# A change to a kernel

A Trainium2 kernel in Tile for eight cores. Each change is traced through the code before it is run; then its result is given, and at the end why.

## The inputs

From the reference program:

~~~python
D_MODEL = 2048
BATCH = 1
SEQ = 512
DEPTH = 1
D_MIX = D_MODEL
NSA_WIDTH = D_MIX // 2
NSA_HEAD_DIM = 64
NSA_HEADS = NSA_WIDTH // NSA_HEAD_DIM
NSA_KV_HEADS = 4
NSA_GROUP = NSA_HEADS // NSA_KV_HEADS
NSA_KV_WIDTH = NSA_KV_HEADS * NSA_HEAD_DIM
CMP_BLOCK = 32
CMP_STRIDE = 16
CMP_HIDDEN = 4 * NSA_HEAD_DIM
SEL_BLOCK = 64
SEL_TOP = 8
SEL_BONUS = 1.0e4
WINDOW = 512
Q_BLOCK = 128
HGRN_WIDTH = D_MIX - NSA_WIDTH
HGRN_HEAD_DIM = 128
HGRN_HEADS = HGRN_WIDTH // HGRN_HEAD_DIM
HGRN_CHUNK = 64
EPS = 1e-6
NEG_INF = -1e30
IN_SPLITS = [NSA_WIDTH] + [NSA_KV_WIDTH] * 6 + [3 * NSA_HEADS, NSA_WIDTH] + [HGRN_WIDTH] * 4
D_IN = sum(IN_SPLITS)
kernel_name = "hymba_nsa_hgrn2_layer"
_drawn_inputs = setup_float32
def setup_float32(seed: int = 0) -> dict:
    key = jax.random.key(0)
    ks = jax.random.split(key, 16)
    nrm = lambda k, shape, s: jax.random.normal(k, shape, dtype=jnp.float32) * s
    gain = lambda k, shape: 1.0 + nrm(k, shape, 0.02)
    return {
        "x": nrm(ks[0], (BATCH, SEQ, D_MODEL), 1.0),
        "norm_in": gain(ks[1], (DEPTH, D_MODEL)),
        "w_in": nrm(ks[2], (DEPTH, D_MODEL, D_IN), D_MODEL ** -0.5),
        "cmp_pe_k": nrm(ks[3], (DEPTH, CMP_BLOCK, NSA_HEAD_DIM), 0.1),
        "cmp_w1_k": nrm(ks[4], (DEPTH, CMP_BLOCK * NSA_HEAD_DIM, CMP_HIDDEN), (CMP_BLOCK * NSA_HEAD_DIM) ** -0.5),
        "cmp_w2_k": nrm(ks[5], (DEPTH, CMP_HIDDEN, NSA_HEAD_DIM), CMP_HIDDEN ** -0.5),
        "cmp_pe_v": nrm(ks[6], (DEPTH, CMP_BLOCK, NSA_HEAD_DIM), 0.1),
        "cmp_w1_v": nrm(ks[7], (DEPTH, CMP_BLOCK * NSA_HEAD_DIM, CMP_HIDDEN), (CMP_BLOCK * NSA_HEAD_DIM) ** -0.5),
        "cmp_w2_v": nrm(ks[8], (DEPTH, CMP_HIDDEN, NSA_HEAD_DIM), CMP_HIDDEN ** -0.5),
        "lower_bounds": nrm(ks[9], (DEPTH + 1, HGRN_WIDTH), 0.1),
        "nsa_out_norm": gain(ks[10], (DEPTH, NSA_WIDTH)),
        "hgrn_out_norm": gain(ks[11], (DEPTH, HGRN_WIDTH)),
        "w_out": nrm(ks[12], (DEPTH, D_MIX, D_MODEL), D_MIX ** -0.5),
        "final_norm": gain(ks[13], (D_MODEL,)),
    }
def setup_float32(seed=0):
    import zlib
    import numpy as np
    out = dict(_drawn_inputs(seed))
    spreads = {}
    factors = {'norm_in': 2.769,
     'cmp_pe_k': 8.0,
     'nsa_out_norm': 32.608,
     'hgrn_out_norm': 31.459,
     'final_norm': 7.692,
     'cmp_pe_v': 4.57}
    for name, (base, spread) in spreads.items():
        noise = np.random.default_rng([zlib.crc32(name.encode()), seed]).standard_normal(out[name].shape)
        drawn = base * np.exp(spread * noise) if base else spread * noise
        out[name] = __import__('jax').numpy.asarray(drawn.astype(out[name].dtype))
    for name, factor in factors.items():
        out[name] = (out[name] * factor).astype(out[name].dtype)
    return out
def setup_inputs():
    return {k: jnp.asarray(v).astype(jnp.bfloat16) for k, v in setup_float32(0).items()}
~~~

## The kernel

This version passes the check below.

~~~python
import numpy as np
import ml_dtypes
import concourse.bass as bass
from concourse import mybir
BF = mybir.dt.bfloat16
F32 = mybir.dt.float32
ACT = mybir.ActivationFunctionType
ALU = mybir.AluOpType
AX = mybir.AxisListType
S = 512
D = 2048
NT = 4
NK = 16
NEG = -1e30
EPS = 1e-6
def input_shard_spec():
    return {}
def _consts():
    p = np.arange(128)[:, None]
    f = np.arange(128)[None, :]
    ident = (p == f).astype(np.float32)
    m1 = np.where(f > p, NEG, 0.0)
    m2 = np.where(p > f, NEG, 0.0)
    mc1 = np.full((128, NT, 32), NEG)
    n = np.arange(32)
    for i in range(NT):
        t = 128 * i + np.arange(128)
        ok = (16 * n[None, :] + 31 <= t[:, None]) & (n[None, :] < 31)
        mc1[:, i, :] = np.where(ok, 0.0, NEG)
    mc2 = np.full((128, 512), NEG)
    t = np.arange(512)
    for nn in range(31):
        mc2[nn] = np.where(t >= 16 * nn + 31, 0.0, NEG)
    hm = np.zeros((128, 8, 128))
    for l in range(7):
        L = 1 << l
        same = (p // (2 * L)) == (f // (2 * L))
        hm[:, l, :] = same & ((p % (2 * L)) < L) & ((f % (2 * L)) >= L)
    hm[:, 7, :] = ident
    c = np.concatenate([m1, m2, mc1.reshape(128, -1), mc2, hm.reshape(128, -1)], axis=1)
    return ident.astype(ml_dtypes.bfloat16), c.astype(ml_dtypes.bfloat16)
def _augc():
    pos = np.zeros((8, 512 * 2 + 128), np.float32)
    s = np.arange(512) - 256.0
    for b in range(2):
        a = pos[:, 512 * b:512 * (b + 1)]
        a[0] = s
        a[1] = s
        a[2 + 2 * b] = 1.0
        a[3 + 2 * b] = 1.0
    a = pos[:, 1024:]
    ce = 16.0 * np.arange(31) + 31 - 256
    a[0, :31] = ce
    a[1, :31] = ce
    a[6, :31] = 1.0
    a[7, :31] = 1.0
    return pos.astype(ml_dtypes.bfloat16)
def _slopes():
    s = (2.0 ** (-8.0 * np.arange(1, 17) / 16)).astype(np.float32)
    hi = s.astype(ml_dtypes.bfloat16)
    lo = (s - hi.astype(np.float32)).astype(ml_dtypes.bfloat16)
    out = np.zeros((8, NT, 2, 32), ml_dtypes.bfloat16)
    for c in range(8):
        for h in range(2):
            out[c, :, h, 0] = hi[2 * c + h]
            out[c, :, h, 1] = lo[2 * c + h]
    return out.reshape(8, NT * 64)
def kernel(tc, ins, outs):
    nc = tc.nc
    pid = nc.sync.partition_id()
    grp = pid // 2
    apid = nc.scalar.partition_id()
    sp = nc.sync
    aq = nc.scalar
    w_in = ins["w_in"][0]
    GRP = [list(range(8))]
    idn, cpk = _consts()
    idram = nc.inline_tensor(idn, name="ipack")
    cdram = nc.inline_tensor(cpk, name="cpack")
    adram = nc.inline_tensor(_augc(), name="apack")
    sdram = nc.inline_tensor(_slopes(), name="spack")
    with tc.sbuf_pool(name="sb", bufs=1) as sb, tc.sbuf_pool(name="wk", bufs=3) as wk, \
            tc.psum_pool(name="ps", bufs=1) as ps:
        NB = {"mm": 3, "st": 2, "ob": 2, "pm": 1}
        def bank(tag="mm", dt=F32):
            return ps.tile([128, 512 if dt == F32 else 1024], dt, name=tag, tag=tag, bufs=NB[tag])
        mhalf = sb.tile([128, 8], F32, name="mhalf")
        nc.gpsimd.memset(mhalf[:], -0.5)
        def rpow(dst, src):
            nc.gpsimd.tensor_tensor(dst, src, mhalf[:, 0:src.shape[1]], op=ALU.pow)
        identt = sb.tile([128, 128], BF, name="identt")
        ident = identt[:]
        sp.dma_start(out=ident, in_=idram[:, :])
        rows = sb.tile([128, 128], BF, name="rows")
        nc.vector.memset(rows[:], 0.0)
        grow = sb.tile([128, 128], BF, name="grow")
        nc.vector.memset(grow[:], 0.0)
        sp.dma_start(out=grow[0:16, :], in_=ins["norm_in"][0].rearrange("(k p) -> k p", p=128))
        aq.dma_start(out=rows[32:48, :], in_=ins["cmp_pe_k"][0].rearrange("(j h) d -> j (h d)", h=2))
        aq.dma_start(out=rows[64:80, :], in_=ins["cmp_pe_v"][0].rearrange("(j h) d -> j (h d)", h=2))
        aq.dma_start(out=rows[96:98, :], in_=ins["lower_bounds"][:, bass.ds(apid * 128, 128)])
        aq.dma_start(out=rows[98:99, :], in_=ins["nsa_out_norm"][:, bass.ds(apid * 128, 128)])
        aq.dma_start(out=rows[99:100, :], in_=ins["hgrn_out_norm"][:, bass.ds(apid * 128, 128)])
        xtt = sb.tile([128, NT * 8 * 258], BF, name="xtt", tag="xt")
        xt = xtt[:, 0:NT * D].rearrange("p (i d) -> p i d", i=NT)
        x2 = ins["x"][0].rearrange("(i p) d -> p i d", p=128)
        def wload(tile, c0, off, n):
            sp.dma_start(out=tile[:, :, c0:c0 + n],
                         in_=w_in[:, bass.ds(off, n)].rearrange("(k p) c -> p k c", p=128))
        wT1 = sb.tile([128, NK, 128], BF, name="wT1")
        wT2 = sb.tile([128, NK, 128], BF, name="wT2")
        wT3 = sb.tile([128, NK, 128], BF, name="wT3")
        wT4 = sb.tile([128, NK, 128], BF, name="wT4")
        wT5 = sb.tile([128, NK, 128], BF, name="wT5")
        wN1 = sb.tile([128, NK, 262], BF, name="wN1")
        wN2 = sb.tile([128, NK, 256], BF, name="wN2")
        for i in range(2):
            sp.dma_start(out=xt[:, i, :], in_=x2[:, i, :])
        wload(wT5, 0, pid * 128 + 4656, 128)
        for i in range(2, NT):
            sp.dma_start(out=xt[:, i, :], in_=x2[:, i, :])
        wload(wT4, 0, pid * 128 + 3632, 128)
        wload(wT2, 0, grp * 64 + 1536, 64)
        wload(wT2, 64, grp * 64 + 2048, 64)
        wload(wT3, 0, pid * 128, 128)
        maug = sb.tile([128, NT, 64], BF, name="maug")
        sp.dma_start(out=maug[:].rearrange("p i c -> p (i c)"), in_=sdram[bass.ds(pid, 1), :].to_broadcast([128, NT * 64]))
        maug4 = maug[:].rearrange("p i (h c) -> p i h c", h=2)
        kaug = [sb.tile([128, 512], BF, name=f"kaug{b}") for b in range(2)]
        kcaug = sb.tile([128, 128], BF, name="kcaug")
        nc.gpsimd.memset(kcaug[0:64, :], 0.0)
        sp.dma_start(out=kaug[0][64:72, :], in_=adram[:, 0:512])
        sp.dma_start(out=kaug[1][64:72, :], in_=adram[:, 512:1024])
        sp.dma_start(out=kcaug[64:72, :], in_=adram[:, 1024:1152])
        wload(wT1, 0, grp * 64 + 1024, 64)
        wload(wT1, 64, grp * 64 + 1280, 64)
        cp = sb.tile([128, 128 * 2 + 128 + 512 + 1024], BF, name="cp")
        sp.dma_start(out=cp[:], in_=cdram[:, :])
        m1 = cp[:, 0:128]
        m2 = cp[:, 128:256]
        mc1 = cp[:, 256:384].rearrange("p (i n) -> p i n", i=NT)
        mc2 = cp[:, 384:896]
        hm = cp[:, 896:1920].rearrange("p (l t) -> p l t", l=8)
        wload(wN1, 0, grp * 64 + 1792, 64)
        wload(wN1, 64, grp * 64 + 2304, 64)
        wload(wN1, 128, pid * 6 + 2560, 6)
        wload(wN1, 134, pid * 128 + 2608, 128)
        w1 = sb.tile([128, 2, NK, 256], BF, name="w1", tag="w1")
        sp.dma_start(out=w1[:, 0], in_=ins["cmp_w1_k"][0].rearrange("(k p) c -> p k c", p=128))
        sp.dma_start(out=w1[:, 1], in_=ins["cmp_w1_v"][0].rearrange("(k p) c -> p k c", p=128))
        w2 = sb.tile([128, 2, 128], BF, name="w2")
        sp.dma_start(out=w2[:, :, 0:64], in_=ins["cmp_w2_k"][0].rearrange("(k p) c -> p k c", p=128))
        sp.dma_start(out=w2[:, :, 64:128], in_=ins["cmp_w2_v"][0].rearrange("(k p) c -> p k c", p=128))
        wload(wN2, 0, pid * 128 + 5680, 128)
        wload(wN2, 128, pid * 128 + 6704, 128)
        wo = sb.tile([128, NK, 256], BF, name="wo")
        wod = ins["w_out"][0].rearrange("(a r p) c -> p r a c", a=2, p=128)
        wo4 = wo[:].rearrange("p (r a) c -> p r a c", a=2)
        for a in range(2):
            sp.dma_start(out=wo4[:, :, a, :], in_=wod[:, :, a, bass.ds(pid * 256, 256)])
        xres = sb.tile([128, NT, 256], BF, name="xres")
        sp.dma_start(out=xres[:], in_=x2[:, :, bass.ds(pid * 256, 256)])
        fbc = sb.tile([128, 256], BF, name="fbc")
        sp.dma_start(out=fbc[:], in_=ins["final_norm"][None, bass.ds(pid * 256, 256)].to_broadcast([128, 256]))
        pg = bank("ob", BF)
        nc.tensor.transpose(pg[:, 0:128], grow[:], ident)
        gcol = sb.tile([128, 16, 1], F32, name="gcol")
        nc.vector.tensor_copy(gcol[:, :, 0], pg[:, 0:16])
        pr = bank("pm", BF)
        nc.tensor.transpose(pr[:, 0:128], rows[:], ident)
        cols = sb.tile([128, 128], BF, name="cols")
        nc.vector.tensor_copy(cols[:], pr[:, 0:128])
        dl = sb.tile([128, 1], F32, name="dl")
        nc.vector.tensor_tensor(dl[:], cols[:, 96:97], cols[:, 97:98], op=ALU.subtract)
        ogn = sb.tile([128, 2], F32, name="ogn")
        nc.vector.tensor_copy(ogn[:], cols[:, 98:100])
        thl = sb.tile([128, 1], F32, name="thl")
        nc.scalar.activation(thl[:], dl[:], ACT.Tanh, scale=0.5)
        fB = sb.tile([128, 1], F32, name="fB")
        fA = sb.tile([128, 1], F32, name="fA")
        fnB = sb.tile([128, 1], F32, name="fnB")
        nc.vector.tensor_scalar(fB[:], thl[:], -0.25, 0.25, op0=ALU.mult, op1=ALU.add)
        nc.vector.tensor_scalar(fA[:], fB[:], -1.0, 1.0, op0=ALU.mult, op1=ALU.add)
        nc.vector.tensor_scalar(fnB[:], fB[:], -1.0, None, op0=ALU.mult)
        hT = sb.tile([128, NK, S], BF, name="hT", tag="hT")
        bf_ = bank()
        ss2 = sb.tile([128, NT, 2], F32, name="ss2")
        def transpose_x(i):
            ti = slice(i * 128, (i + 1) * 128)
            for g in range(2):
                pt = bank("st" if g else "mm", BF)
                for k in range(8):
                    kk = 8 * g + k
                    nc.tensor.transpose(pt[:, k * 128:(k + 1) * 128], xt[:, i, kk * 128:(kk + 1) * 128], ident)
                nd = 4 if g else 8
                nc.vector.tensor_tensor(hT[:, 8 * g:8 * g + nd, ti], pt[:, 0:nd * 128].rearrange("p (k t) -> p k t", t=128),
                                        gcol[:, 8 * g:8 * g + nd, :].to_broadcast([128, nd, 128]), op=ALU.mult)
                for k in range(nd, 8):
                    nc.scalar.activation(hT[:, 8 * g + k, ti], pt[:, k * 128:(k + 1) * 128], ACT.Copy,
                                         scale=gcol[:, 8 * g + k, :])
        def squares(i):
            for g in range(2):
                jk = wk.tile([128, 1024], BF, name="junk", tag="junk", bufs=2)
                xs = xt[:, i, g * 1024:(g + 1) * 1024]
                if i < 3:
                    nc.scalar.activation(jk[:], xs, ACT.Square, accum_out=ss2[:, i, g:g + 1])
                else:
                    nc.vector.scalar_tensor_tensor(jk[:], xs, 1.0, xs, op0=ALU.mult, op1=ALU.mult,
                                                   accum_out=ss2[:, i, g:g + 1])
        def first(i):
            ti = slice(i * 128, (i + 1) * 128)
            for k in range(NK):
                nc.tensor.matmul(bf_[:, ti], lhsT=wT5[:, k, :], rhs=hT[:, k, ti], start=(k == 0), stop=(k == NK - 1))
        ss = sb.tile([128, NT], F32, name="ss")
        rstd = sb.tile([128, NT], F32, name="rstd")
        nrA = sb.tile([128, NT, 3], F32, name="nrA")
        hrstd = sb.tile([128, NT], F32, name="hrstd")
        rh = sb.tile([128, 2, NT], BF, name="rh")
        rbc = sb.tile([128, S], F32, name="rbc")
        def statistics():
            nc.vector.tensor_tensor(ss[:], ss2[:, :, 0], ss2[:, :, 1], op=ALU.add)
            nc.vector.tensor_scalar(rstd[:], ss[:], 1.0 / D, EPS, op0=ALU.mult, op1=ALU.add)
            for q, w in enumerate((4.0 / 64, 4.0 / 128, 4.0 * EPS)):
                nc.vector.tensor_scalar(nrA[:, :, q], rstd[:], w, None, op0=ALU.mult)
            rpow(rstd[:], rstd[:])
            nc.vector.tensor_scalar(hrstd[:], rstd[:], 0.5, None, op0=ALU.mult)
            nc.vector.tensor_copy(rh[:, 0, :], rstd[:])
            nc.vector.tensor_tensor(rh[:, 1, :], rstd[:], rh[:, 0, :], op=ALU.subtract)
        def broadcast_rstd():
            rb = bank("pm")
            for i in range(NT):
                for q in range(2):
                    nc.tensor.matmul(rb[:, i * 128:(i + 1) * 128], lhsT=rh[:, q, i:i + 1].to_broadcast([128, 128]),
                                     rhs=ident, start=(q == 0), stop=(q == 1))
            nc.vector.tensor_copy(rbc[:], rb[:])
        def projT(w, evac):
            b = bank()
            for k in range(NK):
                nc.tensor.matmul(b[:], lhsT=w[:, k, :], rhs=hT[:, k, :], start=(k == 0), stop=(k == NK - 1))
                if k % 4 == 3 and k < NK - 1:
                    yield
            evac(b)
            yield
        Ks, Qs = [], []
        for l in range(9):
            kb = sb.tile([128, S], BF, name=f"kb{l}")
            qb = sb.tile([128, S], BF, name=f"qb{l}")
            if 0 < l < 7:
                nc.gpsimd.memset(kb[:], 0.0)
            if l < 7:
                nc.gpsimd.memset(qb[:], 0.0)
            Ks.append(kb)
            Qs.append(qb)
        fz = sb.tile([128, S], F32, name="fz")
        th = sb.tile([128, S], F32, name="th")
        ff = sb.tile([128, S], F32, name="ff")
        KS = sb.tile([128, S], F32, name="KS")
        qh = sb.tile([128, S], F32, name="qh")
        QP = sb.tile([128, S], F32, name="QP")
        qhb = sb.tile([128, S], BF, name="qhb")
        def evac_f():
            nc.vector.tensor_tensor(fz[:], bf_[:], rbc[:], op=ALU.mult)
            nc.scalar.activation(th[:], fz[:], ACT.Tanh, scale=0.5)
            nc.vector.tensor_scalar(ff[:], th[:], fB[:], fA[:], op0=ALU.mult, op1=ALU.add)
            nc.gpsimd.tensor_scalar(KS[:], th[:], fnB[:], fB[:], op0=ALU.mult, op1=ALU.add)
        def evac_q(b):
            nc.vector.tensor_tensor(qh[:], b[:], rbc[:], op=ALU.mult)
            nc.vector.tensor_tensor(QP[:], qh[:], ff[:], op=ALU.mult)
            nc.scalar.activation(qhb[:], qh[:], ACT.Copy)
            doubling()
        def evac_k(b):
            for a in range(2):
                nc.vector.tensor_tensor(kaug[a][0:64, :], b[64 * a:64 * a + 64, :], rbc[64 * a:64 * a + 64, :], op=ALU.mult)
        qaug = [sb.tile([128, S], BF, name=f"qaug{h}") for h in range(2)]
        def evac_qa(b):
            for h in range(2):
                nc.vector.scalar_tensor_tensor(qaug[h][0:64, :], b[64 * h:64 * h + 64, :], 0.125,
                                               rbc[64 * h:64 * h + 64, :], op0=ALU.mult, op1=ALU.mult)
        def augrows(nr):
            pm = bank("pm", BF)
            for i in range(NT):
                nc.tensor.transpose(pm[0:64, i * 128:(i + 1) * 128], maug[:, i, :], ident)
            for h in range(2):
                nc.vector.tensor_copy(qaug[h][64:64 + nr, :], pm[32 * h:32 * h + nr, 0:512])
        kcv = [sb.tile([128, S], BF, name=f"kcv{b}") for b in range(2)]
        def evac_c(b):
            for a in range(2):
                src = b[64 * a:64 * a + 64, :]
                nc.vector.tensor_tensor(kcv[a][0:64, :], src, rbc[64 * a:64 * a + 64, :], op=ALU.mult)
                nc.gpsimd.tensor_copy(kcv[a][64:128, 0:511], kcv[a][0:64, 1:512])
        def doubling():
            T = ff
            for l in range(9):
                L = 1 << l
                nb = S // (2 * L)
                q3 = QP[:].rearrange("p (b h t) -> p b h t", h=2, t=L)
                k3 = KS[:].rearrange("p (b h t) -> p b h t", h=2, t=L)
                qd = Qs[l][:].rearrange("p (b h t) -> p b h t", h=2, t=L)
                kd = Ks[l][:].rearrange("p (b h t) -> p b h t", h=2, t=L)
                nc.scalar.activation(qd[:, :, 1, :], q3[:, :, 1, :], ACT.Copy)
                if l == 0:
                    nc.scalar.activation(Ks[0][:], KS[:], ACT.Copy)
                else:
                    nc.scalar.activation(kd[:, :, 0, :], k3[:, :, 0, :], ACT.Copy)
                if l == 8:
                    break
                t3 = T[:, 0:2 * nb].rearrange("p (b h) -> p b h", h=2)
                nc.vector.tensor_tensor(q3[:, :, 1, :], q3[:, :, 1, :], t3[:, :, 0:1].to_broadcast([128, nb, L]), op=ALU.mult)
                nc.gpsimd.tensor_tensor(k3[:, :, 0, :], k3[:, :, 0, :], t3[:, :, 1:2].to_broadcast([128, nb, L]), op=ALU.mult)
                T2 = sb.tile([128, nb], F32, name=f"T{l}")
                nc.vector.tensor_tensor(T2[:], t3[:, :, 0], t3[:, :, 1], op=ALU.mult)
                T = T2
        nm = sb.tile([128, NT, 2, 3], F32, name="nm")
        def rowmax(i, h, a):
            ti = slice(i * 128, (i + 1) * 128)
            n = (i + 1) * 128
            lg = bank("st")
            nc.tensor.matmul(lg[:, 0:n], lhsT=qaug[h][0:66, ti], rhs=kaug[a][0:66, 0:n], start=True, stop=False)
            nc.tensor.matmul(lg[:, i * 128:n], lhsT=ident, rhs=m1, start=False, stop=True)
            nc.vector.tensor_reduce(nm[:, i, h, a:a + 1], lg[:, 0:n], axis=AX.X, op=ALU.max)
        A7, A8, AM = {}, {}, {}
        def cross7(c):
            bk = bank("st")
            nc.tensor.matmul(bk[:, 0:128], lhsT=Ks[7][:, (c - 1) * 128:c * 128], rhs=Qs[7][:, c * 128:(c + 1) * 128], start=True, stop=True)
            A7[c] = sb.tile([128, 128], BF, name=f"a7{c}")
            nc.scalar.activation(A7[c][:], bk[:, 0:128], ACT.Copy)
        def cross8(s):
            bk = bank("st")
            nc.tensor.matmul(bk[:, 0:256], lhsT=Ks[8][:, s * 128:(s + 1) * 128], rhs=Qs[8][:, 256:512], start=True, stop=True)
            A8[s] = sb.tile([128, 256], BF, name=f"a8{s}")
            nc.scalar.activation(A8[s][:], bk[:, 0:256], ACT.Copy)
        def within(c, g):
            cs = slice(c * 128, (c + 1) * 128)
            if g == 0:
                AM[c] = sb.tile([128, 8, 128], BF, name=f"am{c}")
            bk = bank("st")
            for l4 in range(4):
                l = g * 4 + l4
                kk = Ks[0] if l == 7 else Ks[l]
                qq = qhb if l == 7 else Qs[l]
                nc.tensor.matmul(bk[:, l4 * 128:(l4 + 1) * 128], lhsT=kk[:, cs], rhs=qq[:, cs], start=True, stop=True)
            nc.vector.tensor_tensor(AM[c][:, g * 4:(g + 1) * 4, :], bk[:].rearrange("p (l t) -> p l t", l=4),
                                    hm[:, g * 4:(g + 1) * 4, :], op=ALU.mult)
        hids = []
        def compress(a, hh):
            if not hids:
                hids.append(bank("ob"))
            hid = hids[0]
            o = (a * 2 + hh) * 32
            for j in range(NK):
                nc.tensor.matmul(hid[:, o:o + 31], lhsT=w1[:, a, j, hh * 128:(hh + 1) * 128],
                                 rhs=kcv[a][:, 2 * j:2 * j + 481:16], start=(j == 0), stop=(j == NK - 1))
            for j in range(NK):
                nc.tensor.matmul(hid[:, o + 31:o + 32], lhsT=w1[:, a, j, hh * 128:(hh + 1) * 128],
                                 rhs=cols[:, 32 + 32 * a + j:32 + 32 * a + j + 1], start=(j == 0), stop=(j == NK - 1))
        def gelu():
            hb = sb.tile([128, 4, 1], F32, name="hb")
            hid3 = hids[0][:, 0:128].rearrange("p (a n) -> p a n", a=4)
            nc.vector.tensor_copy(hb[:], hid3[:, :, 31:32])
            u = sb.tile([128, 4, 31], F32, name="u")
            nc.vector.tensor_tensor(u[:], hid3[:, :, 0:31], hb[:].to_broadcast([128, 4, 31]), op=ALU.add)
            u2 = sb.tile([128, 4, 31], F32, name="u2")
            nc.vector.tensor_tensor(u2[:], u[:], u[:], op=ALU.mult)
            nc.vector.tensor_scalar(u2[:], u2[:], 0.044715, 1.0, op0=ALU.mult, op1=ALU.add)
            nc.vector.tensor_tensor(u2[:], u2[:], u[:], op=ALU.mult)
            nc.scalar.activation(u2[:], u2[:], ACT.Tanh, scale=0.7978845608028654)
            nc.vector.scalar_tensor_tensor(ge[:, :, 0:31], u2[:], 1.0, u[:], op0=ALU.add, op1=ALU.mult)
        ge = sb.tile([128, 4, 128], BF, name="ge")
        nc.gpsimd.memset(ge[:], 0.0)
        vcaug = sb.tile([128, 65], BF, name="vcaug")
        def kvcompressed():
            kcp = bank("pm")
            for hh in range(2):
                nc.tensor.matmul(kcp[:, 0:31], lhsT=w2[:, hh, :], rhs=ge[:, hh, 0:31], start=(hh == 0), stop=(hh == 1))
            nc.vector.tensor_scalar(kcaug[0:64, 0:31], kcp[0:64, 0:31], 0.5, None, op0=ALU.mult)
            vcp = bank("pm")
            for hh in range(2):
                nc.tensor.matmul(vcp[:, 0:64], lhsT=ge[:, 2 + hh, :], rhs=w2[:, hh, 64:128], start=(hh == 0), stop=(hh == 1))
            nc.vector.tensor_scalar(vcaug[:, 0:64], vcp[:, 0:64], 0.5, None, op0=ALU.mult)
            nc.gpsimd.memset(vcaug[:, 64:65], 1.0)
        vaug = [sb.tile([128, NT, 65], BF, name=f"vaug{a}") for a in range(2)]
        for a in range(2):
            nc.gpsimd.memset(vaug[a][:, :, 64:65], 1.0)
        sza = sb.tile([128, NT, 128], F32, name="sza")
        gt = sb.tile([128, NT, 6], F32, name="gt")
        szh = sb.tile([128, NT, 128], F32, name="szh")
        vh = sb.tile([128, NT, 128], BF, name="vh")
        def silu(dst, src, i):
            tz = wk.tile([128, 128], F32, name="tz", tag="tz")
            nc.scalar.activation(tz[:], src, ACT.Tanh, scale=hrstd[:, i:i + 1])
            nc.vector.scalar_tensor_tensor(dst, tz[:], 1.0, src, op0=ALU.add, op1=ALU.mult)
        def rowmax_c():
            lgc = bank("st")
            for i in range(NT):
                for h in range(2):
                    o = (i * 2 + h) * 32
                    nc.tensor.matmul(lgc[:, o:o + 32], lhsT=qaug[h][0:66, i * 128:(i + 1) * 128], rhs=kcaug[0:66, 0:32],
                                     start=True, stop=False)
                    nc.tensor.matmul(lgc[:, o:o + 32], lhsT=ident, rhs=mc1[:, i, :], start=False, stop=True)
            nc.vector.tensor_reduce(nm[:, :, :, 2], lgc[:, 0:256].rearrange("p (a n) -> p a n", n=32), axis=AX.X, op=ALU.max)
            nc.vector.tensor_scalar(nm[:, :, :, 2], nm[:, :, :, 2], -1e28, None, op0=ALU.max)
            nm2 = nm[:].rearrange("p i h b -> p (i h) b")
            mv = maug[:].rearrange("p i (h c) -> p (i h) c", h=2)[:, :, 2:8].rearrange("p a (b c) -> p a b c", c=2)
            nc.vector.tensor_scalar(mv[:, :, :, 0], nm2, -1.0, None, op0=ALU.mult)
            tm = sb.tile([128, 8, 3], F32, name="tm")
            nc.vector.scalar_tensor_tensor(tm[:], nm2, -1.0, mv[:, :, :, 0], op0=ALU.mult, op1=ALU.subtract)
            nc.vector.tensor_copy(mv[:, :, :, 1], tm[:])
        def natural1(i):
            b = bank()
            for k in range(NK):
                nc.tensor.matmul(b[:, 0:262], lhsT=hT[:, k, i * 128:(i + 1) * 128], rhs=wN1[:, k, :],
                                 start=(k == 0), stop=(k == NK - 1))
                if k % 4 == 3 and k < NK - 1:
                    yield
            for a in range(2):
                nc.scalar.activation(vaug[a][:, i, 0:64], b[:, 64 * a:64 * a + 64], ACT.Copy, scale=rstd[:, i:i + 1])
            nc.scalar.activation(gt[:, i, :], b[:, 128:134], ACT.Tanh, scale=hrstd[:, i:i + 1])
            nc.vector.tensor_scalar(gt[:, i, :], gt[:, i, :], 0.5, 0.5, op0=ALU.mult, op1=ALU.add)
            silu(sza[:, i, :], b[:, 134:262], i)
            yield
        mixT = [sb.tile([128, 2, 128], BF, name=f"mixT{i}") for i in range(NT)]
        mall = sb.tile([128, NT, 8, 256], BF, name="mall", tag="w1")
        yall = sb.tile([128, NT, 8, 258], BF, name="yall", tag="xt")
        out2 = outs[0][0].rearrange("(i p) d -> p i d", p=128)
        mxs = {}
        def natural2(i):
            b = bank()
            for k in range(NK):
                nc.tensor.matmul(b[:, 0:256], lhsT=hT[:, k, i * 128:(i + 1) * 128], rhs=wN2[:, k, :],
                                 start=(k == 0), stop=(k == NK - 1))
                if k % 4 == 3 and k < NK - 1:
                    yield
            nc.scalar.activation(vh[:, i, :], b[:, 0:128], ACT.Copy, scale=rstd[:, i:i + 1])
            silu(szh[:, i, :], b[:, 128:256], i)
            yield
        def normscale(ss_, i, q):
            n = ss_.shape[1]
            st = wk.tile([128, 2], F32, name="st", tag="st")
            nc.vector.tensor_scalar(st[:, 0:n], ss_, nrA[:, i, q:q + 1], nrA[:, i, 2:3], op0=ALU.mult, op1=ALU.add)
            rpow(st[:, 0:n], st[:, 0:n])
            return st
        def hgrn(c):
            ob = bank("ob")
            mms = [(AM[c][:, l, :], vh[:, c, :]) for l in range(8)]
            if c in A7:
                mms.append((A7[c][:], vh[:, c - 1, :]))
            if c >= 2:
                for s in range(2):
                    mms.append((A8[s][:, (c - 2) * 128:(c - 1) * 128], vh[:, s, :]))
            for q, (l_, r_) in enumerate(mms):
                nc.tensor.matmul(ob[:, 0:128], lhsT=l_, rhs=r_, start=(q == 0), stop=(q == len(mms) - 1))
            sq = wk.tile([128, 128], F32, name="sq", tag="sq")
            s1 = wk.tile([128, 1], F32, name="s1", tag="s1")
            nc.scalar.activation(sq[:], ob[:, 0:128], ACT.Square, accum_out=s1[:])
            oz = wk.tile([128, 128], F32, name="ozh", tag="ozh")
            nc.vector.tensor_tensor(oz[:], ob[:, 0:128], szh[:, c, :], op=ALU.mult)
            st = normscale(s1[:], c, 1)
            mx = wk.tile([128, 128], BF, name="mxh", tag="mxh", bufs=4)
            nc.scalar.activation(mx[:], oz[:], ACT.Copy, scale=st[:, 0:1])
            mxs[(c, 1)] = mx
        def mixed(i):
            pm = bank("pm", BF)
            for kind in range(2):
                nc.tensor.transpose(pm[:, kind * 128:(kind + 1) * 128], mxs[(i, kind)][:], ident)
            nc.vector.tensor_tensor(mixT[i][:], pm[:, 0:256].rearrange("p (a t) -> p a t", a=2),
                                    ogn[:].rearrange("p (a o) -> p a o", o=1).to_broadcast([128, 2, 128]), op=ALU.mult)
            inc = cc.remote_dma_broadcast_einops(mall[:, i], mixT[i][:].rearrange("p a t -> p (a t)"),
                                                 remote_sem=cc.sems[i], repeat="R p f -> S p R f")
            cc.wait_inc(cc.sems[i], inc, acquire=[mall[:, i]])
        def scores(i, u):
            ti = slice(i * 128, (i + 1) * 128)
            n = (i + 1) * 128
            st = bank("st")
            if u == 4:
                for h in range(2):
                    nc.tensor.matmul(st[:, h * 128:(h + 1) * 128], lhsT=kcaug[0:72, :], rhs=qaug[h][0:72, ti], start=True, stop=False)
                    nc.tensor.matmul(st[:, h * 128:(h + 1) * 128], lhsT=ident, rhs=mc2[:, ti], start=False, stop=True)
                n = 256
            else:
                h, a = u // 2, u % 2
                for j in range(i + 1):
                    nc.tensor.matmul(st[:, j * 128:(j + 1) * 128], lhsT=kaug[a][0:72, j * 128:(j + 1) * 128],
                                     rhs=qaug[h][0:72, ti], start=True, stop=(j < i))
                nc.tensor.matmul(st[:, i * 128:n], lhsT=ident, rhs=m2, start=False, stop=True)
            pT = wk.tile([128, 512], BF, name="pT", tag="pT", bufs=6)
            nc.scalar.activation(pT[:, 0:n], st[:, 0:n], ACT.Exp)
            pTs[(i, u)] = pT
        obs, pTs = {}, {}
        def values(i, u):
            pT = pTs[(i, u)]
            if i not in obs:
                obs[i] = bank("ob")
            o3 = obs[i][:, 0:390].rearrange("p (h b d) -> p h b d", h=2, b=3)
            if u == 4:
                for h in range(2):
                    nc.tensor.matmul(o3[:, h, 0, :], lhsT=pT[:, h * 128:(h + 1) * 128], rhs=vcaug[:], start=True, stop=True)
            else:
                h, a = u // 2, u % 2
                for j in range(i + 1):
                    nc.tensor.matmul(o3[:, h, 1 + a, :], lhsT=pT[:, j * 128:(j + 1) * 128], rhs=vaug[a][:, j, :],
                                     start=(j == 0), stop=(j == i))
        def combine(i):
            o3 = obs[i][:, 0:390].rearrange("p (b d) -> p b d", b=6)
            sc6 = wk.tile([128, 6, 1], F32, name="sc6", tag="sc6")
            nc.vector.tensor_scalar(sc6[:], o3[:, :, 64:65], 1e-30, None, op0=ALU.max)
            nc.vector.reciprocal(sc6[:], sc6[:])
            nc.vector.tensor_tensor(sc6[:, :, 0], sc6[:, :, 0], gt[:, i, :], op=ALU.mult)
            o6 = wk.tile([128, 6, 64], F32, name="o6", tag="o6")
            nc.vector.tensor_tensor(o6[:], o3[:, :, 0:64], sc6[:].to_broadcast([128, 6, 64]), op=ALU.mult)
            o6 = o6[:].rearrange("p (h b) d -> p h b d", h=2)
            oc = wk.tile([128, 2, 64], F32, name="oc", tag="oc")
            nc.vector.tensor_tensor(oc[:], o6[:, :, 0, :], o6[:, :, 1, :], op=ALU.add)
            nc.vector.tensor_tensor(oc[:], oc[:], o6[:, :, 2, :], op=ALU.add)
            sq = wk.tile([128, 128], F32, name="sq", tag="sq")
            s2 = wk.tile([128, 2], F32, name="s2", tag="s2")
            for h in range(2):
                nc.scalar.activation(sq[:, h * 64:(h + 1) * 64], oc[:, h, :], ACT.Square, accum_out=s2[:, h:h + 1])
            oz = wk.tile([128, 2, 64], F32, name="oza", tag="oza")
            nc.gpsimd.tensor_tensor(oz[:], oc[:], sza[:, i, :].rearrange("p (h d) -> p h d", h=2), op=ALU.mult)
            st = normscale(s2[:], i, 0)
            mx = wk.tile([128, 128], BF, name="mxa", tag="mxa", bufs=4)
            nc.vector.tensor_tensor(mx[:].rearrange("p (h d) -> p h d", h=2), oz[:],
                                    st[:].rearrange("p (h o) -> p h o", o=1).to_broadcast([128, 2, 64]), op=ALU.mult)
            mxs[(i, 0)] = mx
        def project(i):
            b = bank()
            nc.tensor.matmul(b[:, 0:256], lhsT=ident, rhs=xres[:, i, :], start=True, stop=False)
            for k in range(NK):
                r, a = k // 2, k % 2
                nc.tensor.matmul(b[:, 0:256], lhsT=mall[:, i, r, a * 128:(a + 1) * 128], rhs=wo[:, k, :],
                                 start=False, stop=(k == NK - 1))
                if k % 4 == 3 and k < NK - 1:
                    yield
            ys = wk.tile([128, 258], BF, name="ys", tag="ys", bufs=4)
            sfp = wk.tile([128, 1], F32, name="sfp", tag="sfp", bufs=2)
            jy = wk.tile([128, 256], BF, name="jy", tag="jy", bufs=2)
            nc.scalar.activation(jy[:], b[:, 0:256], ACT.Square, accum_out=sfp[:])
            nc.vector.tensor_tensor(ys[:, 0:256], b[:, 0:256], fbc[:], op=ALU.mult)
            nc.vector.tensor_copy(ys[:, 256:257], sfp[:])
            nc.vector.tensor_tensor(ys[:, 257:258], sfp[:], ys[:, 256:257], op=ALU.subtract)
            inc = cc.remote_dma_broadcast_einops(yall[:, i], ys[:], remote_sem=cc.sems[4 + i],
                                                 repeat="R p f -> S p R f")
            cc.wait_inc(cc.sems[4 + i], inc, acquire=[yall[:, i]])
            yield
        def finish(i):
            sf = wk.tile([128, 1], F32, name="sf", tag="sf")
            nc.vector.tensor_reduce(sf[:], yall[:, i, :, 256:258], axis=AX.XY, op=ALU.add)
            nc.vector.tensor_scalar(sf[:], sf[:], 1.0 / D, EPS, op0=ALU.mult, op1=ALU.add)
            rpow(sf[:], sf[:])
            of = wk.tile([128, 8, 256], BF, name="of", tag="of", bufs=2)
            nc.vector.tensor_scalar(of[:], yall[:, i, :, 0:256], sf[:], None, op0=ALU.mult)
            sp.dma_start(out=out2[:, i, :], in_=of[:].rearrange("p r c -> p (r c)"))
        T, names = {}, []
        def task(key, fn, pe, deps=(), post=(), bank=None, frees=None, at=0.0, lat=0.15):
            bank = () if bank is None else (bank,) if isinstance(bank, str) else bank
            T[key] = dict(fn=fn, pe=pe, deps=list(deps), post=list(post), bank=bank, frees=frees, at=at, lat=lat)
            names.append(key)
        def chunks(key, gen, pe, deps=(), post=(), at=0.0, n=4):
            for c in range(n):
                last = c == n - 1
                task((key, c) if not last else key, lambda: next(gen), pe,
                     deps=deps if c == 0 else [(key, c - 1)], post=post if last else (), bank="mm" if c == 0 else None,
                     frees=(key, 0) if last else None, at=at, lat=0.15 if last else 0.0)
        E = mybir.EngineType
        with tc.manual_schedule(engines={E.PE, E.Activation, E.DVE}):
            transpose_x(0)
            transpose_x(1)
            squares(0)
            first(0)
            transpose_x(2)
            squares(1)
            first(1)
            transpose_x(3)
            squares(2)
            first(2)
            first(3)
            squares(3)
        task("stat", statistics, 0.0, post=[("DVE", 0.4), ("Pool", 1.0), ("DVE", 0.3)], at=19.0)
        task("rb", broadcast_rstd, 0.45, deps=["stat"], post=[("DVE", 0.6)], bank="pm", frees="rb")
        task("evf", evac_f, 0.0, deps=["rb"], post=[("DVE", 0.6), ("ACT", 0.5), ("DVE", 0.4)])
        chunks("Tq", projT(wT4, evac_q), 1.07, post=[("DVE", 1.2)], at=18.0)
        T["Tq"]["deps"].append("evf")
        task("dbl", lambda: None, 0.0, deps=["Tq"], post=[("x", 13.0)])
        chunks("Tk", projT(wT2, evac_k), 1.07, post=[("DVE", 1.2)], at=19.9)
        T["Tk"]["deps"].append("rb")
        chunks("Tqa", projT(wT3, evac_qa), 1.07, post=[("DVE", 1.2)], at=22.8)
        T["Tqa"]["deps"].append("rb")
        task("aug2", lambda: augrows(2), 0.3, at=23.2, post=[("DVE", 0.7)], bank="pm", frees="aug2")
        chunks("Tc", projT(wT1, evac_c), 1.07, post=[("DVE", 1.2), ("Pool", 1.1)], at=26.2)
        T["Tc"]["deps"].append("rb")
        for i in range(NT):
            for h in range(2):
                for a in range(2):
                    task(("pu", i, h, a), lambda i=i, h=h, a=a: rowmax(i, h, a), 0.066 * (i + 2), deps=["Tk", "Tqa", "aug2"],
                         post=[("DVE", 0.06 + 0.134 * (i + 1))], bank="st", frees=("pu", i, h, a), at=27.8)
        for q in range(4):
            task(("cmp", q), lambda q=q: compress(q // 2, q % 2), 0.85, deps=["Tc"], at=37.5 if q < 2 else 40.7,
                 bank="ob" if q == 0 else None)
        task("gelu", gelu, 0.0, deps=[("cmp", q) for q in range(4)], post=[("DVE", 0.9), ("ACT", 0.25), ("DVE", 0.3)], frees=("cmp", 0))
        task("kvc", kvcompressed, 0.14, deps=["gelu"], at=41.0, post=[("DVE", 0.3)], bank="pm", frees="kvc")
        task("lgc", rowmax_c, 0.42, deps=["kvc", "aug2"] + [("pu", i, h, a) for i in range(NT) for h in range(2) for a in range(2)],
             post=[("DVE", 0.9)], bank="st", frees="lgc")
        task("aug8", lambda: augrows(8), 0.3, deps=["lgc"], post=[("DVE", 0.7)], bank="pm", frees="aug8")
        for c in (1, 3):
            task(("x7", c), lambda c=c: cross7(c), 0.07, deps=["dbl"], post=[("ACT", 0.26)], bank="st", frees=("x7", c))
        for q in range(2):
            task(("x8", q), lambda q=q: cross8(q), 0.13, deps=["dbl"], post=[("ACT", 0.35)], bank="st", frees=("x8", q))
        for c in range(NT):
            for g in range(2):
                task(("am", c, g), lambda c=c, g=g: within(c, g), 0.27, deps=["dbl"], post=[("DVE", 0.6)], bank="st", frees=("am", c, g))
        for i in range(NT):
            chunks(("n1", i), natural1(i), 0.54, deps=["stat"], post=[("ACT", 0.8), ("DVE", 0.2)], at=34.2)
            chunks(("n2", i), natural2(i), 0.53, deps=["stat"], post=[("ACT", 0.5), ("DVE", 0.2)], at=46.9)
        for i in range(NT):
            d = [("am", i, 0), ("am", i, 1), ("n2", i)]
            if i in (1, 3):
                d += [("x7", i), ("n2", i - 1)]
            if i >= 2:
                d += [("x8", 0), ("x8", 1), ("n2", 0), ("n2", 1)]
            task(("hg", i), lambda i=i: hgrn(i), 0.066 * (8 + (i % 2) + 2 * (i >= 2)), deps=d,
                 post=[("ACT", 0.25), ("DVE", 0.3), ("Pool", 0.6), ("ACT", 0.25)], bank="ob", frees=("hg", i), lat=0.5)
            for u in (4, 0, 1, 2, 3):
                task(("S", i, u), lambda i=i, u=u: scores(i, u), 0.27 if u == 4 else 0.066 * (i + 2), deps=["aug8"],
                     post=[("ACT", 0.26 if u == 4 else 0.06 + 0.105 * (i + 1))], bank=("st", "pt"), frees=("S", i, u), lat=0.25)
                task(("V", i, u), lambda i=i, u=u: values(i, u), 0.07 if u == 4 else 0.035 * (i + 1),
                     deps=[("S", i, u)] + ([("V", i, 4)] if u != 4 else []) + [("n1", j) for j in range(i + 1)],
                     bank="ob" if u == 4 else None, frees=(("S", i, u), "pt"), lat=0.1)
            task(("cb", i), lambda i=i: combine(i), 0.0, deps=[("V", i, u) for u in range(5)],
                 post=[("DVE", 1.2), ("ACT", 0.5), ("DVE", 0.1), ("Pool", 0.7), ("DVE", 0.2)], frees=("V", i, 4), lat=0.8)
            task(("mx", i), lambda i=i: mixed(i), 0.14, deps=[("cb", i), ("hg", i)], post=[("DVE", 0.3), ("x", 0.5), ("DMA", 1.5), ("x", 1.9)],
                 bank="pm", frees=("mx", i))
            chunks(("pj", i), project(i), 0.53, deps=[("mx", i)], at=50.8,
                   post=[("ACT", 0.4), ("DVE", 0.2), ("x", 0.6), ("DMA", 1.5), ("x", 1.9)])
            task(("fin", i), lambda i=i: finish(i), 0.0, deps=[("pj", i)], post=[("DVE", 0.2), ("Pool", 0.5), ("DVE", 0.7)])
        FREE_AT = {"tr": 2, "st": 2, "mm": 3, "ob": 2, "pm": 1, "pt": 6}
        HOLD = {"tr": 0, "rb": 0, "S": 0, "V": 0, "pj": 1, "mx": 0, "hg": 1, "pu": 0, "am": 0, "n1": 1, "n2": 1, "gelu": 0}
        rank = {}
        for k in reversed(names):
            pass
        def weight(k):
            t = T[k]
            return t["pe"] + t["lat"] * (1 + len(t["post"])) + sum(d for _, d in t["post"])
        succ = {k: [] for k in T}
        for k in T:
            for d in T[k]["deps"]:
                succ[d].append(k)
        def get_rank(k):
            if k not in rank:
                rank[k] = (20.0 if k[0] in ("am", "x7", "x8") else 0.0) + weight(k) + max([get_rank(n) for n in succ[k]], default=0.0)
            return rank[k]
        order = []
        free = {k: [0.0] * n for k, n in FREE_AT.items()}
        held, done, eng = {}, {}, {}
        t = 18.0
        todo = list(names)
        while todo:
            best = None
            for k in todo:
                x = T[k]
                if any(d not in done for d in x["deps"]):
                    continue
                r = max([x["at"]] + [done[d] for d in x["deps"]])
                if any(not free[n] for n in x["bank"]):
                    continue
                r = max([r] + [min(free[n]) for n in x["bank"]])
                c = (max(r, t), -get_rank(k))
                if best is None or c < best[0]:
                    best = (c, k)
            (start, _), k = best
            x = T[k]
            todo.remove(k)
            for n in x["bank"]:
                free[n].remove(min(free[n]))
                held[k, n] = True
            if x["pe"]:
                t = start + x["pe"]
            e = start + x["pe"]
            rel = None
            for n, (g, d) in enumerate(x["post"]):
                s0 = e + x["lat"]
                if g != "x":
                    s0 = max(s0, eng.get(g, 0.0))
                    eng[g] = s0 + d
                e = s0 + d
                if n == HOLD.get(k[0] if isinstance(k, tuple) else k, 0) or (rel is None and n == len(x["post"]) - 1):
                    rel = e if rel is None else rel
            if isinstance(k, tuple) and k[0] in ("n1", "n2") or k in ("Tq", "Tk", "Tqa", "Tc"):
                rel = e
            done[k] = e + x["lat"]
            if x["frees"] is not None:
                who, tag = x["frees"] if x["frees"][-1] == "pt" else (x["frees"], None)
                tag = tag or T[who]["bank"][0]
                del held[who, tag]
                free[tag].append((e if rel is None else rel) + 0.1)
            order.append((start, k))
        with tc.collective(replica_groups=GRP, shared_outs=[mall[:], yall[:]], sems=8) as cc, \
                tc.manual_schedule(engines={mybir.EngineType.PE, mybir.EngineType.Pool}):
            for _, k in order:
                T[k]["fn"]()
~~~

## The check

Each version is built for the chip and then run in the instruction-level simulator with its race detector on. The run must end, and the outputs must be finite and agree with the reference within bounds. A version can fail by a data race, a semaphore race, a deadlock, NaN or inf, wrong values, a read of memory that it has not written, or a refusal by the build. The simulator fills memory that was never written with NaN and refuses most reads of bytes that still belong to an earlier tile. Tile gives a tile its slot at its first write; tiles of one tag take their slots in the order in which the code first writes them, while other ready work may be reordered; a deadlock over slots is found when the kernel is built.

## Change 1, to the kernel above

~~~diff
--- before.py
+++ after.py
@@ -119,7 +119,6 @@
         wload(wT5, 0, pid * 128 + 4656, 128)
         for i in range(2, NT):
             sp.dma_start(out=xt[:, i, :], in_=x2[:, i, :])
-        wload(wT4, 0, pid * 128 + 3632, 128)
         wload(wT2, 0, grp * 64 + 1536, 64)
         wload(wT2, 64, grp * 64 + 2048, 64)
         wload(wT3, 0, pid * 128, 128)
@@ -132,10 +131,11 @@
         sp.dma_start(out=kaug[0][64:72, :], in_=adram[:, 0:512])
         sp.dma_start(out=kaug[1][64:72, :], in_=adram[:, 512:1024])
         sp.dma_start(out=kcaug[64:72, :], in_=adram[:, 1024:1152])
+        cp = sb.tile([128, 128 * 2 + 128 + 512 + 1024], BF, name="cp")
+        sp.dma_start(out=cp[:, 0:896], in_=cdram[:, 0:896])
+        wload(wT4, 0, pid * 128 + 3632, 128)
         wload(wT1, 0, grp * 64 + 1024, 64)
         wload(wT1, 64, grp * 64 + 1280, 64)
-        cp = sb.tile([128, 128 * 2 + 128 + 512 + 1024], BF, name="cp")
-        sp.dma_start(out=cp[:], in_=cdram[:, :])
         m1 = cp[:, 0:128]
         m2 = cp[:, 128:256]
         mc1 = cp[:, 256:384].rearrange("p (i n) -> p i n", i=NT)
@@ -145,6 +145,7 @@
         wload(wN1, 64, grp * 64 + 2304, 64)
         wload(wN1, 128, pid * 6 + 2560, 6)
         wload(wN1, 134, pid * 128 + 2608, 128)
+        sp.dma_start(out=cp[:, 896:1920], in_=cdram[:, 896:1920])
         w1 = sb.tile([128, 2, NK, 256], BF, name="w1", tag="w1")
         sp.dma_start(out=w1[:, 0], in_=ins["cmp_w1_k"][0].rearrange("(k p) c -> p k c", p=128))
         sp.dma_start(out=w1[:, 1], in_=ins["cmp_w1_v"][0].rearrange("(k p) c -> p k c", p=128))
@@ -200,7 +201,7 @@
                                          scale=gcol[:, 8 * g + k, :])
         def squares(i):
             for g in range(2):
-                jk = wk.tile([128, 1024], BF, name="junk", tag="junk", bufs=2)
+                jk = wk.tile([128, 1024], BF, name="junk", tag="junk" if i < 3 else "junkv", bufs=2 if i < 3 else 1)
                 xs = xt[:, i, g * 1024:(g + 1) * 1024]
                 if i < 3:
                     nc.scalar.activation(jk[:], xs, ACT.Square, accum_out=ss2[:, i, g:g + 1])
@@ -563,38 +564,38 @@
                      frees=(key, 0) if last else None, at=at, lat=0.15 if last else 0.0)
         E = mybir.EngineType
         with tc.manual_schedule(engines={E.PE, E.Activation, E.DVE}):
+            squares(0)
             transpose_x(0)
             transpose_x(1)
-            squares(0)
+            squares(1)
             first(0)
             transpose_x(2)
-            squares(1)
             first(1)
             transpose_x(3)
             squares(2)
+            squares(3)
             first(2)
             first(3)
-            squares(3)
-        task("stat", statistics, 0.0, post=[("DVE", 0.4), ("Pool", 1.0), ("DVE", 0.3)], at=19.0)
+        task("stat", statistics, 0.0, post=[("DVE", 0.4), ("Pool", 1.0), ("DVE", 0.3)], at=18.5)
         task("rb", broadcast_rstd, 0.45, deps=["stat"], post=[("DVE", 0.6)], bank="pm", frees="rb")
         task("evf", evac_f, 0.0, deps=["rb"], post=[("DVE", 0.6), ("ACT", 0.5), ("DVE", 0.4)])
-        chunks("Tq", projT(wT4, evac_q), 1.07, post=[("DVE", 1.2)], at=18.0)
+        chunks("Tk", projT(wT2, evac_k), 1.07, post=[("DVE", 1.2)], at=17.0)
+        T["Tk"]["deps"].append("rb")
+        chunks("Tqa", projT(wT3, evac_qa), 1.07, deps=[("Tk", 2)], post=[("DVE", 1.2)], at=19.9)
+        T["Tqa"]["deps"].append("rb")
+        task("aug2", lambda: augrows(2), 0.3, at=20.3, post=[("DVE", 0.7)], bank="pm", frees="aug2")
+        chunks("Tq", projT(wT4, evac_q), 1.07, deps=[("Tqa", 2)], post=[("DVE", 1.2)], at=23.8)
         T["Tq"]["deps"].append("evf")
         task("dbl", lambda: None, 0.0, deps=["Tq"], post=[("x", 13.0)])
-        chunks("Tk", projT(wT2, evac_k), 1.07, post=[("DVE", 1.2)], at=19.9)
-        T["Tk"]["deps"].append("rb")
-        chunks("Tqa", projT(wT3, evac_qa), 1.07, post=[("DVE", 1.2)], at=22.8)
-        T["Tqa"]["deps"].append("rb")
-        task("aug2", lambda: augrows(2), 0.3, at=23.2, post=[("DVE", 0.7)], bank="pm", frees="aug2")
-        chunks("Tc", projT(wT1, evac_c), 1.07, post=[("DVE", 1.2), ("Pool", 1.1)], at=26.2)
+        chunks("Tc", projT(wT1, evac_c), 1.07, deps=[("Tq", 2)], post=[("DVE", 1.2), ("Pool", 1.1)], at=26.7)
         T["Tc"]["deps"].append("rb")
         for i in range(NT):
             for h in range(2):
                 for a in range(2):
                     task(("pu", i, h, a), lambda i=i, h=h, a=a: rowmax(i, h, a), 0.066 * (i + 2), deps=["Tk", "Tqa", "aug2"],
-                         post=[("DVE", 0.06 + 0.134 * (i + 1))], bank="st", frees=("pu", i, h, a), at=27.8)
+                         post=[("DVE", 0.06 + 0.134 * (i + 1))], bank="st", frees=("pu", i, h, a), at=21.0)
         for q in range(4):
-            task(("cmp", q), lambda q=q: compress(q // 2, q % 2), 0.85, deps=["Tc"], at=37.5 if q < 2 else 40.7,
+            task(("cmp", q), lambda q=q: compress(q // 2, q % 2), 0.85, deps=["Tc"], at=37.2 if q < 2 else 40.4,
                  bank="ob" if q == 0 else None)
         task("gelu", gelu, 0.0, deps=[("cmp", q) for q in range(4)], post=[("DVE", 0.9), ("ACT", 0.25), ("DVE", 0.3)], frees=("cmp", 0))
         task("kvc", kvcompressed, 0.14, deps=["gelu"], at=41.0, post=[("DVE", 0.3)], bank="pm", frees="kvc")
@@ -609,8 +610,8 @@
             for g in range(2):
                 task(("am", c, g), lambda c=c, g=g: within(c, g), 0.27, deps=["dbl"], post=[("DVE", 0.6)], bank="st", frees=("am", c, g))
         for i in range(NT):
-            chunks(("n1", i), natural1(i), 0.54, deps=["stat"], post=[("ACT", 0.8), ("DVE", 0.2)], at=34.2)
-            chunks(("n2", i), natural2(i), 0.53, deps=["stat"], post=[("ACT", 0.5), ("DVE", 0.2)], at=46.9)
+            chunks(("n1", i), natural1(i), 0.54, deps=["stat"], post=[("ACT", 0.8), ("DVE", 0.2)], at=33.2)
+            chunks(("n2", i), natural2(i), 0.53, deps=["stat"], post=[("ACT", 0.5), ("DVE", 0.2)], at=46.5)
         for i in range(NT):
             d = [("am", i, 0), ("am", i, 1), ("n2", i)]
             if i in (1, 3):
@@ -646,12 +647,12 @@
                 succ[d].append(k)
         def get_rank(k):
             if k not in rank:
-                rank[k] = (20.0 if k[0] in ("am", "x7", "x8") else 0.0) + weight(k) + max([get_rank(n) for n in succ[k]], default=0.0)
+                rank[k] = (6.0 if k[0] in ("am", "x7", "x8") else 0.0) + weight(k) + max([get_rank(n) for n in succ[k]], default=0.0)
             return rank[k]
         order = []
         free = {k: [0.0] * n for k, n in FREE_AT.items()}
         held, done, eng = {}, {}, {}
-        t = 18.0
+        t = 17.5
         todo = list(names)
         while todo:
             best = None
~~~

### Trace

1. Hunks, in order.
 - The `wT4` load moves behind `kaug`/`kcaug`, and `cp` is loaded as `[:, 0:896]` then, after `wN1`, `[:, 896:1920]`.
 - `junk` gets a second tag `junkv` (bufs 1) for `i == 3`.
 - The manual prologue reorders `squares` around `transpose_x` and `first`.
 - The task list becomes Tk, Tqa, Tq, Tc. New deps are `("Tk", 2)`, `("Tqa", 2)` and `("Tq", 2)`; several `at` values change. These touch tags `mm` (3 banks) and `pm` (1), and through `pu` and `cmp` also `st` and `ob`.
 - The rank bonus drops from 20 to 6, and `t` starts at 17.5.

2. Loads. `m1`, `m2`, `mc1` and `mc2` end at column 896, which the first `cp` DMA writes. `hm` is `cp[:, 896:1920]`, 1024 columns, which the second writes. Both destinations have the source's width, and the union is all 1920 columns. `wT4` is still written by `wload(wT4, 0, pid * 128 + 3632, 128)` before `projT(wT4, evac_q)` reads it. Nothing is left unwritten.

3. `junkv`: does it fit? It adds 1024 × 2 = 2048 bytes per partition. The `sb` tiles come to about 166,272 bytes (`xtt` 16,512, `w1` 16,384, `hT` 16,384, the 18 `kb`/`qb` 18,432, and so on), and `wk` to about 36,512. With the addition the total is about 204,832 bytes against about 212,800 usable: roughly 8 KiB to spare.

4. Prologue. `squares(i)` reads only `xt` and writes `jk` and `ss2[:, i, g]`, so it may precede `transpose_x(i)`. `statistics` still follows all four. First writes on tag `mm` are: transpose 0 takes slot A, transpose 1 slot B, `first(0)` gives `bf_` slot C, transpose 2 takes A again, transpose 3 takes B. That closes, with one fact to carry on: `bf_` keeps slot C until its last reader, `nc.vector.tensor_tensor(fz[:], bf_[:], rbc[:], op=ALU.mult)` in `evac_f`.

5. What does `evac_f` need? `rbc`, written by `broadcast_rstd` from PE matmuls in tag `pm`. `evac_k`, `evac_qa` and `evac_q` also read `rbc`. So before `rb` runs on PE, no `mm` bank opened by a projection can be freed, and `bf_` cannot be freed either. Only A and B are open to projections. The model in the list scheduler has `"mm": 3` all free and does not count `bf_`. The question is therefore whether a third `mm` chunk 0 precedes `rb` in `order`.

6. Ranks, with R = rank of `Tq`.
 - R contains `dbl` (13.3), the bonus of 6 and `hg`; it exceeds the `Tc` chain, and were `Tc` longer, the `Tq` chunks would only rise.
 - Chunk weight is 1.07 with lat 0. So `("Tq",0)` = 3.21 + R.
 - `("Tqa",0)` = 6.42 + R, `("Tqa",1)` = 5.35 + R, `("Tqa",2)` = 4.28 + R, through the new dep.
 - `("Tk",1)` = 8.56 + R, `("Tk",2)` = 7.49 + R.
 - `evf` = 2.1 + R. `rb` = 0.45 + 0.3 + 0.6 + 2.1 + R = 3.45 + R.
 - `stat` = 0.6 + 1.7 + 3.45 + R = 5.75 + R.

7. The loop by hand; the key is `(max(r, t), -get_rank(k))`.
 - t = 17.5: `("Tk",0)`, t becomes 18.57. First `mm` bank.
 - 18.57: `stat` (at 18.5) ties with `("Tk",1)`; 8.56 beats 5.75. t = 19.64.
 - 19.64: `("Tk",2)`, 7.49 beats 5.75. t = 20.71.
 - 20.71: `Tk`'s last chunk needs `rb`. `("Tqa",0)`, 6.42, beats `stat`. Second `mm` bank; t = 21.78.
 - 21.78: `stat`, 5.75, now beats `("Tqa",1)`, 5.35. Its posts run DVE 21.93–22.33, Pool 22.48–23.48, DVE 23.63–23.93; done is 24.08.
 - `("Tqa",1)` runs to 22.85 and `("Tqa",2)` to 23.92.
 - 23.92: `rb` cannot start before 24.08. `("Tq",0)` (at 23.8, dep done at 23.92) has key 23.92 and the model has one `mm` free. It is chosen.

8. Could `aug2` alter this? It is ready from 20.71 with a rank far below the chunks, having only the `pu`/`lgc` chain and no `dbl`. If it did go at 23.92 it would take the single `pm` bank that `rb` needs, and `rb` would be later still. `("Tq",0)` precedes `rb` either way.

9. What that means on the machine. The final loop emits tasks under `tc.manual_schedule(engines={mybir.EngineType.PE, mybir.EngineType.Pool})`, so PE follows the code: Tk chunks, Tqa chunks, `("Tq",0)`, then `rb`. Tk sits in A and Tqa in B, and `bf_` in C. The first matmul of `("Tq",0)` needs a fourth `mm` slot. A waits for `evac_k`, B for `evac_qa`, C for `evac_f`; all three wait for `rbc`, and `rbc` waits for `rb`'s matmuls behind the blocked one on PE. `tc.manual_schedule` keeps PE in the order in which the code wrote its instructions, so nothing overtakes. This is a cycle.

10. Does the former order show the same? There `("Tq",0)` runs 18.0–19.07, `stat` wins at 19.07 (5.75 over 2.14) and is done at 21.37. `Tk` opens the second bank near 21.2 and `Tqa` is held to 22.8, so `rb` comes third at about 22.28, with two banks open. The count of slots agrees with a passing version, and the new deps are what raised the chunk ranks above `stat`.

11. Remaining places. The lower bonus and the later `at` values reorder tasks after `rb`; their dataflow deps are kept in `T`, and the new deps only add order. No semaphore count or collective call is altered.

12. Weighing. The cycle follows from the printed numbers and is independent of runtime timing, since `order` is computed in Python. Data hazards, unwritten reads and space all closed. The forecast is a deadlock over the three `mm` slots, found while the kernel is built.

Verdict before the run: it deadlocks (chance of passing: 5 in 100).

### Result

The version deadlocked.

~~~text
concourse.bass_interp.DeadlockException: Deadlock detected!
Tile mm_479 (needed by I-480, InstMatmult from kernel.py::240) is waiting for a slot of tag 'mm' (without tag= or offset=, a tile's tag is its name) of pool 'ps' (bufs=3); all of that tag's slots are held by mm_192, mm_444, mm_457.
Tile mall_258 (needed by I-440, InstRemoteDMABroadcastHostgenTriggerAnt from kernel.py::697) is waiting for a slot of tag 'w1' of pool 'sb' (bufs=1); all of that tag's slots are held by w1_156.
If the tiles on a line above must be live at the same time, raise bufs= for their tag or give some of them another tag.
Core 0, ins I-481, InstMatmult from kernel.py::240 deadlocked waiting for instruction I-480, InstMatmult from kernel.py::240 to start in instruction I-481
Core 0, ins I-482, InstMatmult from kernel.py::240 deadlocked waiting for instruction I-481, InstMatmult from kernel.py::240 to start in instruction I-482
Core 0, ins I-485, InstMatmult from kernel.py::234 deadlocked waiting for instruction I-483, InstMatmult from kernel.py::240 to start in instruction I-485
Core 0, ins I-486, InstMatmult from kernel.py::234 deadlocked waiting for instruction I-485, InstMatmult from kernel.py::234 to start in instruction I-486
Core 0, ins I-487, InstMatmult from kernel.py::234 deadlocked waiting for instruction I-486, InstMatmult from kernel.py::234 to start in instruction I-487
Core 0, ins I-489, InstMatmult from kernel.py::234 deadlocked waiting for instruction I-486, InstMatmult from kernels/tile_own_c
~~~

## Why change 1 failed

Another version passed the same check. Against the failing version:

~~~diff
--- before.py
+++ after.py
@@ -576,9 +576,10 @@
             squares(3)
             first(2)
             first(3)
+        task("bf", lambda: None, 0.0, bank="mm")
         task("stat", statistics, 0.0, post=[("DVE", 0.4), ("Pool", 1.0), ("DVE", 0.3)], at=18.5)
         task("rb", broadcast_rstd, 0.45, deps=["stat"], post=[("DVE", 0.6)], bank="pm", frees="rb")
-        task("evf", evac_f, 0.0, deps=["rb"], post=[("DVE", 0.6), ("ACT", 0.5), ("DVE", 0.4)])
+        task("evf", evac_f, 0.0, deps=["rb", "bf"], post=[("DVE", 0.6), ("ACT", 0.5), ("DVE", 0.4)], frees="bf")
         chunks("Tk", projT(wT2, evac_k), 1.07, post=[("DVE", 1.2)], at=17.0)
         T["Tk"]["deps"].append("rb")
         chunks("Tqa", projT(wT3, evac_qa), 1.07, deps=[("Tk", 2)], post=[("DVE", 1.2)], at=19.9)
@@ -664,7 +665,7 @@
                 if any(not free[n] for n in x["bank"]):
                     continue
                 r = max([r] + [min(free[n]) for n in x["bank"]])
-                c = (max(r, t), -get_rank(k))
+                c = (max(r, t) if x["pe"] else r, -get_rank(k))
                 if best is None or c < best[0]:
                     best = (c, k)
             (start, _), k = best
~~~

The prologue's `bf_` holds one of the three `mm` slots until `evac_f` reads it, but the list scheduler starts with `"mm": 3` all free, so the order it builds can need four. The change adds `deps=[("Tk", 2)]` and `deps=[("Tqa", 2)]`, which lift the first three Tk chunks and `("Tqa", 0)` above `stat` in rank. `stat` slips to 21.78, `rb` cannot start before 24.08, and `("Tq", 0)` is taken at 23.92.

PE follows the code order there. The first Tq matmul, I-480, needs mm_479. The slots are held by mm_192 (likely `bf_`), mm_444 (likely Tk) and mm_457 (likely Tqa). All three are freed only by evacuations that read `rbc`, which comes from the `rb` matmuls (likely I-485 on) behind I-480. The `mall`/`w1` line follows: `compress` is queued behind too.

The earlier kernel also failed to count `bf_`, but `rb` came there with only Tq and Tk open.

The repair cures it. `task("bf", ..., bank="mm")` with `frees="bf"` counts the slot, and `r` as key for tasks without PE time lets `bf` reserve it first and starts `stat` at 18.5. By the same arithmetic, `bf` without the new key would lose to `("Tq", 0)` at 23.92, 2.25 + R against 3.21 + R (not run).

The rule is the message's: a tile waits while all slots of its tag are held.

On a chip. The build stops while the instructions are being ordered, so no program exists and nothing reaches a chip.

The trace in hindsight. Step 7 decided it, with step 5 supplying the uncounted bank. Its times recount exactly, and the printed ids agree: from mm_457 to mm_479 lie one tile, 12 Tqa matmuls and 9 `statistics` instructions, with no `aug2` between, which settles step 8.

Step 11 is false in "the later `at` values reorder tasks after rb": only Tq (18.0 to 23.8) and Tc (26.2 to 26.7) moved later, and `("Tq", 0)` is emitted before `rb`. The other changed `at` values fell. Its "the new deps only add order" leaves out that deps also feed `get_rank`, the effect that steps 6 and 10 use. The finding does not rest on this step.

To carry over. When a change reorders tasks in a hand-written list scheduler, check that its free-slot counts include tiles opened before the loop, such as `bf_`, and that, while all slots of a tag are held, no task needing another slot of that tag precedes the one whose result frees the held slots.
